# A change to a kernel

A Trainium2 kernel in Tile for eight cores. Each change is traced through the code before it is run; then its result is given, and at the end why.

## The inputs

From the reference program:

~~~python
D_MODEL = 1024
BATCH = 1
SEQ = 512
DEPTH = 1
HGRN_HEADS = 4
HGRN_HEAD_DIM = 128
HGRN_WIDTH = HGRN_HEADS * HGRN_HEAD_DIM
HGRN_CHUNK = 64
FOX_HEADS = 8
FOX_HEAD_DIM = 64
FOX_WIDTH = FOX_HEADS * FOX_HEAD_DIM
FOX_QBLOCK = 128
PEER_HEADS = 8
PEER_DK = 256
PEER_DK_HALF = PEER_DK // 2
N_KEYS = 128
N_EXPERTS = N_KEYS * N_KEYS
PEER_TOPK = 16
PEER_CHUNK = 128
RMS_EPS = 1e-6
_IN_SIZES = (HGRN_WIDTH, HGRN_WIDTH, HGRN_WIDTH, HGRN_WIDTH,
             FOX_WIDTH, FOX_WIDTH, FOX_WIDTH, FOX_HEADS,
             D_MODEL, D_MODEL)
IN_WIDTH = sum(_IN_SIZES)
IN_SPLITS = tuple(int(v) for v in np.cumsum(_IN_SIZES)[:-1])
kernel_name = "hgrn2_fox_gated_peer_block"
_drawn_inputs = setup_float32
def setup_float32(seed: int = 0) -> dict:
    key = jax.random.key(0)
    ks = jax.random.split(key, 16)
    f32 = jnp.float32
    nrm = lambda k, shape, s: jax.random.normal(k, shape, f32) * s
    return {
        "x": nrm(ks[0], (BATCH, SEQ, D_MODEL), 1.0),
        "norm_mix_w": 1.0 + nrm(ks[1], (DEPTH, D_MODEL), 0.02),
        "w_in": nrm(ks[2], (DEPTH, D_MODEL, IN_WIDTH), D_MODEL ** -0.5),
        "hgrn_lb_logits": nrm(ks[3], (DEPTH + 1, HGRN_WIDTH), 0.5),
        "hgrn_norm_w": 1.0 + nrm(ks[4], (DEPTH, HGRN_WIDTH), 0.02),
        "fox_f_bias": 2.0 + nrm(ks[5], (DEPTH, FOX_HEADS), 0.5),
        "w_branch_hgrn": nrm(ks[6], (DEPTH, HGRN_WIDTH, D_MODEL), HGRN_WIDTH ** -0.5),
        "w_branch_fox": nrm(ks[7], (DEPTH, FOX_WIDTH, D_MODEL), FOX_WIDTH ** -0.5),
        "w_out": nrm(ks[8], (DEPTH, D_MODEL, D_MODEL), D_MODEL ** -0.5),
        "norm_ffn_w": 1.0 + nrm(ks[9], (DEPTH, D_MODEL), 0.02),
        "peer_w_q": nrm(ks[10], (DEPTH, D_MODEL, PEER_HEADS * PEER_DK), D_MODEL ** -0.5),
        "peer_sub_keys": nrm(ks[11], (DEPTH, PEER_HEADS, 2, N_KEYS, PEER_DK_HALF), PEER_DK_HALF ** -0.5),
        "peer_u": nrm(ks[12], (DEPTH, N_EXPERTS, D_MODEL), D_MODEL ** -0.5),
        "peer_v": nrm(ks[13], (DEPTH, N_EXPERTS, D_MODEL), 0.5),
        "norm_final_w": 1.0 + nrm(ks[14], (D_MODEL,), 0.02),
    }
def setup_float32(seed=0):
    import zlib
    import numpy as np
    out = dict(_drawn_inputs(seed))
    spreads = {}
    factors = {'hgrn_norm_w': 3.012, 'norm_final_w': 2.874}
    for name, (base, spread) in spreads.items():
        noise = np.random.default_rng([zlib.crc32(name.encode()), seed]).standard_normal(out[name].shape)
        drawn = base * np.exp(spread * noise) if base else spread * noise
        out[name] = __import__('jax').numpy.asarray(drawn.astype(out[name].dtype))
    for name, factor in factors.items():
        out[name] = (out[name] * factor).astype(out[name].dtype)
    return out
def setup_inputs():
    return {k: jnp.asarray(v).astype(jnp.bfloat16) for k, v in setup_float32(0).items()}
~~~

## The kernel

This version passes the check below.

~~~python
import concourse.bass as bass
from concourse import mybir
from concourse.kernels.custom_comms.mesh import (
    tile_mesh_allgather_device,
    tile_mesh_alltoall_device,
    tile_mesh_einops_device,
    tile_mesh_reducescatter_device,
)
BF = mybir.dt.bfloat16
F32 = mybir.dt.float32
U32 = mybir.dt.uint32
A = mybir.AluOpType
AF = mybir.ActivationFunctionType
AX = mybir.AxisListType
RG = [list(range(8))]
ALL = ("core_a", "core_b", "hbm")
NQ = 4
def input_shard_spec():
    return {
        "hgrn_lb_logits": (None, ("core_a", "core_b")),
        "hgrn_norm_w": (None, ALL),
        "fox_f_bias": (None, ALL),
        "peer_w_q": (None, None, ALL),
        "peer_sub_keys": (None, ALL, None, None, None),
        "peer_u": (None, ALL, None),
        "peer_v": (None, ALL, None),
    }
def kernel(tc, ins, outs):
    nc = tc.nc
    V, S, G, PE, SP = nc.vector, nc.scalar, nc.gpsimd, nc.tensor, nc.sync
    pid = SP.partition_id()
    x = ins["x"]
    w_in = ins["w_in"]
    with (
        tc.sbuf_pool(name="keep", bufs=1) as keep,
        tc.psum_pool(name="ps", bufs=1) as ps,
    ):
        def bank(dt=F32, tag="mx"):
            n = 512 if dt == F32 else 1024
            return ps.tile([128, n], dt, tag=tag, name=tag, bufs={"mx": 4, "ut": 2, "v": 2}[tag])
        ident = keep.tile([128, 128], BF, name="ident")
        G.memset(ident[:], 1.0)
        G.affine_select(ident[:], ident[:], pattern=[[-1, 128]], compare_op=A.is_equal, fill=0.0, base=0, channel_multiplier=1)
        epst = keep.tile([128, 1], F32, name="epst")
        V.memset(epst[:], 1e-6)
        mhalf = keep.tile([128, 4], F32, name="mhalf")
        V.memset(mhalf[:], -0.5)
        peer_cm = tc.sbuf_pool(name="mixp", bufs=1)
        mp = peer_cm.__enter__()
        xt = [mp.tile([128, 1024], BF, name=f"x{i}", tag=f"x{i}") for i in range(4)]
        for i in range(4):
            (SP if i % 2 == 0 else S).dma_start(out=xt[i][:], in_=x[0, 128 * i:128 * i + 128, :])
        wnb = mp.tile([128, 1024], BF, name="wnb")
        S.dma_start(out=wnb[:], in_=ins["norm_mix_w"][0:1, :].partition_broadcast(128))
        wst = mp.tile([128, 8, 768], BF, name="wst")
        wv = mp.tile([128, 8, 192], BF, name="wv")
        wff = mp.tile([128, 8, 8], BF, name="wff")
        def wcols(off, n):
            return w_in[0, :, bass.ds(off, n)].rearrange("(k p) c -> p k c", p=128)
        head = (pid // 2) * 128
        par = (pid % 2) * 64
        SP.dma_start(out=wst[:, :, 0:128], in_=wcols(head + 512, 128))
        SP.dma_start(out=wst[:, :, 128:256], in_=wcols(head, 128))
        SP.dma_start(out=wst[:, :, 256:320], in_=wcols(pid * 64 + 2560, 64))
        SP.dma_start(out=wff[:, :, 0:1], in_=wcols(pid + 3584, 1))
        SP.dma_start(out=wst[:, :, 384:448], in_=wcols(pid * 64 + 2048, 64))
        SP.dma_start(out=wst[:, :, 448:512], in_=wcols(pid * 64 + 1536, 64))
        SP.dma_start(out=wv[:, :, 0:64], in_=wcols(head + 1088 - par, 64))
        SP.dma_start(out=wv[:, :, 64:128], in_=wcols(pid * 64 + 1024, 64))
        SP.dma_start(out=wv[:, :, 128:192], in_=wcols(pid * 64 + 3072, 64))
        SP.dma_start(out=wst[:, :, 512:640], in_=wcols(pid * 128 + 3592, 128))
        SP.dma_start(out=wst[:, :, 640:768], in_=wcols(pid * 128 + 4616, 128))
        lbt = mp.tile([128, 2], BF, name="lbt")
        G.dma_start(out=lbt[:], in_=ins["hgrn_lb_logits"].rearrange("a c -> c a"))
        nwt = mp.tile([128, 1], BF, name="nwt")
        G.dma_start(out=nwt[64:128, :], in_=ins["hgrn_norm_w"].rearrange("a c -> c a"))
        fbt = mp.tile([128, 1], BF, name="fbt")
        G.dma_start(out=fbt[64:65, :], in_=ins["fox_f_bias"][:, :])
        wab = mp.tile([128, 8, 1024], BF, name="wab")
        SP.dma_start(out=wab[0:64], in_=ins["w_branch_fox"][0].rearrange("(s p) n -> p s n", p=64))
        SP.dma_start(out=wab[64:128], in_=ins["w_branch_hgrn"][0].rearrange("(s p) n -> p s n", p=64))
        wout = mp.tile([128, 8, 1024], BF, name="wout")
        SP.dma_start(out=wout[:], in_=ins["w_out"][0].rearrange("(k p) n -> p k n", p=128))
        xown = mp.tile([64, 1024], BF, name="xown")
        SP.dma_start(out=xown[:], in_=x[0, bass.ds(pid * 64, 64), :])
        wfb = mp.tile([64, 1024], BF, name="wfb")
        SP.dma_start(out=wfb[:], in_=ins["norm_ffn_w"][0:1, :].partition_broadcast(64))
        wlb = keep.tile([64, 1024], BF, name="wlb")
        SP.dma_start(out=wlb[:], in_=ins["norm_final_w"][:].unsqueeze(0).partition_broadcast(64))
        wq = keep.tile([128, 8, 256], BF, name="wq")
        SP.dma_start(out=wq[:], in_=ins["peer_w_q"][0].rearrange("(k p) n -> p k n", p=128))
        keys = keep.tile([128, 2, 128], BF, name="keys")
        SP.dma_start(out=keys[:], in_=ins["peer_sub_keys"][0, 0].rearrange("a n d -> n a d"))
        ut = keep.tile([128, 8, 2048], BF, name="ut")
        us = []
        for e in range(16):
            u = keep.tile([128, 1024], BF, tag="us", name="us", bufs=8)
            SP.dma_start(out=u[:], in_=ins["peer_u"][0, 128 * e:128 * e + 128, :])
            us.append(u)
        hmask = mp.tile([128, 32], F32, name="hmask")
        G.memset(hmask[:], 1.0)
        for j in range(4):
            G.affine_select(hmask[32 * j:32 * j + 32, :], hmask[32 * j:32 * j + 32, :], pattern=[[1, 32]], compare_op=A.is_ge, fill=0.0, base=0, channel_multiplier=-1)
        fmask = mp.tile([128, 128], BF, name="fmask")
        G.memset(fmask[:], 0.0)
        G.affine_select(fmask[:], fmask[:], pattern=[[-1, 128]], compare_op=A.is_ge, fill=-1e30, base=0, channel_multiplier=1)
        ones = mp.tile([128, 512], BF, name="ones")
        G.memset(ones[:], 1.0)
        onef = mp.tile([128, 128], F32, name="onef")
        G.memset(onef[:], 1.0)
        vblk = mp.tile([128, 4, 4, 128], BF, name="vblk")
        G.memset(vblk[:], 0.0)
        stb = mp.tile([128, 4, 128], BF, name="stb")
        G.memset(stb[:], 0.0)
        xT = mp.tile([128, 8, 512], BF, name="xT")
        ssq = mp.tile([128, 4], F32, name="ssq")
        rst = mp.tile([128, 4], F32, name="rst")
        junk = mp.tile([128, 1024], BF, name="junk")
        for i in range(4):
            S.activation(junk[:], xt[i][:], AF.Square, accum_out=ssq[:, i:i + 1])
            V.tensor_scalar(rst[:, i:i + 1], ssq[:, i:i + 1], 1.0 / 1024, 1e-6, op0=A.mult, op1=A.add)
            G.tensor_tensor(rst[:, i:i + 1], rst[:, i:i + 1], mhalf[:, i:i + 1], op=A.pow)
            V.scalar_tensor_tensor(xt[i][:], xt[i][:], rst[:, i:i + 1], wnb[:], op0=A.mult, op1=A.mult)
            pt = bank(BF)
            for k in range(8):
                PE.transpose(pt[:, 128 * k:128 * k + 128], xt[i][:, 128 * k:128 * k + 128], ident[:])
            V.tensor_copy(xT[:, :, 128 * i:128 * i + 128], pt[:].rearrange("p (k t) -> p k t", k=8))
        def proj(lo, n):
            p = bank()
            for k in range(8):
                PE.matmul(p[0:n, :], lhsT=wst[:, k, lo:lo + n], rhs=xT[:, k, :], start=(k == 0), stop=(k == 7))
            return p
        lb = mp.tile([128, 4], F32, name="lb")
        V.tensor_tensor(lb[:, 0:1], lbt[:, 0:1], lbt[:, 1:2], op=A.subtract)
        S.activation(lb[:, 1:2], lb[:, 0:1], AF.Tanh, scale=0.5)
        V.tensor_scalar(lb[:, 2:3], lb[:, 1:2], 0.25, 0.75, op0=A.mult, op1=A.add)
        V.tensor_scalar(lb[:, 3:4], lb[:, 1:2], -0.25, 0.25, op0=A.mult, op1=A.add)
        lbA, lbB = lb[:, 2:3], lb[:, 3:4]
        nlbB = mp.tile([128, 1], F32, name="nlbB")
        V.tensor_scalar(nlbB[:], lbB, -1.0, None, op0=A.mult)
        thf = mp.tile([128, 512], F32, name="thf")
        pf = proj(0, 128)
        S.activation(thf[:], pf[:], AF.Tanh, scale=0.5)
        pq = proj(128, 128)
        sq = mp.tile([128, 512], BF, name="sq")
        S.activation(sq[:], pq[:], AF.Silu)
        kk = mp.tile([128, 512], BF, name="kk")
        V.tensor_scalar(kk[:], thf[:], nlbB[:], lbB, op0=A.mult, op1=A.add)
        pk = proj(256, 64)
        pff = bank()
        for k in range(8):
            PE.matmul(pff[64:65, :], lhsT=wff[:, k, 0:1], rhs=xT[:, k, :], start=(k == 0), stop=(k == 7))
        fk = mp.tile([64, 512], BF, name="fk")
        S.copy(fk[:], pk[0:64, :])
        zf = mp.tile([128, 4, 512], F32, name="zf")
        V.tensor_scalar(zf[64:65, 0, :], pff[64:65, :], fbt[64:65, :], None, op0=A.add)
        pqg = proj(384, 128)
        fq = mp.tile([64, 512], BF, name="fq")
        S.mul(fq[:], pqg[0:64, :], 0.125)
        sg = mp.tile([128, 512], BF, name="sg")
        S.activation(sg[64:128, :], pqg[64:128, :], AF.Silu)
        vh = mp.tile([128, 4, 128], BF, name="vh")
        vf = mp.tile([128, 4, 64], BF, name="vf")
        for i2 in range(2):
            pv = bank()
            for i in (2 * i2, 2 * i2 + 1):
                o = 192 * (i % 2)
                for k in range(8):
                    PE.matmul(pv[:, o:o + 192], lhsT=xT[:, k, 128 * i:128 * i + 128], rhs=wv[:, k, :], start=(k == 0), stop=(k == 7))
            pv3 = pv[:, 0:384].rearrange("p (i c) -> p i c", i=2)
            S.copy(vh[:, 2 * i2:2 * i2 + 2, :], pv3[:, :, 0:128])
            V.tensor_copy(vf[:, 2 * i2:2 * i2 + 2, :], pv3[:, :, 128:192])
        for j in range(4):
            G.tensor_copy(vblk[32 * j:32 * j + 32, :, j, :], vh[32 * j:32 * j + 32, :, :])
        gab = mp.tile([128, 8, 2, 64], BF, name="gab")
        for g in range(2):
            pg = proj(512 + 128 * g, 128)
            S.activation(gab[:, :, g, :], pg[:].rearrange("p (s t) -> p s t", s=8), AF.Tanh, scale=0.5)
        gr = mp.tile([128, 8, 2, 64], BF, name="gr")
        tile_mesh_alltoall_device(tc, gr[:].rearrange("p s g t -> p s (g t)"), gab[:].rearrange("p s g t -> p s (g t)"), replica_groups=RG)
        lf = mp.tile([128, 512], F32, name="lf", tag="x0")
        S.activation(lf[:], thf[:], AF.Ln, bias=lbA, scale=lbB)
        L = mp.tile([128, 16, 32], F32, name="L", tag="x1")
        V.tensor_tensor_scan(L[:].rearrange("p c t -> p (c t)"), ones[:], lf[:], 0.0, op0=A.mult, op1=A.add)
        Lr = mp.tile([128, 16, 32], F32, name="Lr", tag="x2")
        V.tensor_tensor(Lr[:], L[:], L[:, :, 15:16].to_broadcast([128, 16, 32]), op=A.subtract)
        Lr2 = Lr[:].rearrange("p c t -> p (c t)")
        eq = mp.tile([128, 512], BF, name="eq")
        S.activation(eq[:], Lr2, AF.Exp)
        ek = mp.tile([128, 512], BF, name="ek")
        S.activation(ek[:], Lr2, AF.Exp, scale=-1.0)
        qd = mp.tile([128, 512], BF, name="qd")
        V.tensor_tensor(qd[:], sq[:], eq[:], op=A.mult)
        kd = mp.tile([128, 512], BF, name="kd")
        V.tensor_tensor(kd[:], kk[:], ek[:], op=A.mult)
        Fc = mp.tile([128, 15], F32, name="Fc")
        V.tensor_tensor(Fc[:].unsqueeze(2), L[:, 1:16, 15:16], L[:, 0:15, 15:16], op=A.subtract)
        S.activation(Fc[:], Fc[:], AF.Exp)
        ptk = bank(BF)
        for i in range(4):
            PE.transpose(ptk[:, 128 * i:128 * i + 128], kd[:, 128 * i:128 * i + 128], ident[:])
        kdn = mp.tile([128, 512], BF, name="kdn")
        V.tensor_copy(kdn[:], ptk[:, 0:512])
        psc = bank()
        for i in range(4):
            PE.matmul(psc[:, 128 * i:128 * i + 128], lhsT=kd[:, 128 * i:128 * i + 128], rhs=qd[:, 128 * i:128 * i + 128], start=True, stop=True)
        psc3 = psc[:].rearrange("p (i t) -> p i t", i=4)
        for j in range(4):
            r = slice(32 * j, 32 * j + 32)
            V.tensor_tensor(stb[r, :, 32 * j:32 * j + 32], psc3[r, :, 32 * j:32 * j + 32], hmask[r, :].unsqueeze(1).to_broadcast([32, 4, 32]), op=A.mult)
        Q = [None] * 16
        R = [None] * 16
        for i in range(4):
            pkv = bank()
            PE.matmul(pkv[:], lhsT=kdn[:, 128 * i:128 * i + 128], rhs=vblk[:, i].rearrange("p j v -> p (j v)"), start=True, stop=True)
            for j in range(4):
                c = 4 * i + j
                if c == 15:
                    break
                Q[c] = mp.tile([128, 128], F32, tag="Q", name="Q", bufs=3)
                if c == 0:
                    V.tensor_copy(Q[c][:], pkv[:, 0:128])
                else:
                    V.scalar_tensor_tensor(Q[c][:], Q[c - 1][:], Fc[:, c - 1:c], pkv[:, 128 * j:128 * j + 128], op0=A.mult, op1=A.add)
                R[c + 1] = mp.tile([128, 128], BF, tag="R", name="R", bufs=15)
                S.mul(R[c + 1][:], Q[c][:], Fc[:, c:c + 1])
        po = bank()
        for i in range(4):
            PE.matmul(po[:, 128 * i:128 * i + 128], lhsT=vh[:, i, :], rhs=stb[:, i, :], start=True, stop=False)
            for j in range(4):
                c = 4 * i + j
                if c:
                    PE.matmul(po[:, 32 * c:32 * c + 32], lhsT=R[c][:], rhs=qd[:, 32 * c:32 * c + 32], start=False, stop=(j == 3))
        osq = mp.tile([128, 512], BF, name="osq")
        S.activation(osq[:], po[:], AF.Square)
        pss = bank()
        PE.matmul(pss[:], lhsT=ones[:, 0:128], rhs=osq[:], start=True, stop=True)
        orr = mp.tile([128, 512], F32, name="orr")
        S.activation(orr[64:128], pss[64:128, :], AF.Ln, bias=epst[64:128, :], scale=1.0 / 128)
        S.activation(orr[64:128], orr[64:128], AF.Exp, scale=-0.5)
        ab = mp.tile([128, 8, 64], BF, name="ab")
        ab2 = ab[:].rearrange("p s t -> p (s t)")
        ot = mp.tile([128, 512], F32, name="ot")
        V.tensor_tensor(ot[64:128], po[64:128, :], orr[64:128], op=A.mult)
        V.scalar_tensor_tensor(ab2[64:128], ot[64:128], nwt[64:128, :], sg[64:128, :], op0=A.mult, op1=A.mult)
        z = zf[64:65]
        V.tensor_scalar(z[:, 1, :], z[:, 0, :], -1.0, None, op0=A.mult)
        V.tensor_tensor(z[:, 1, :], z[:, 0, :], z[:, 1, :], op=A.max)
        S.activation(z[:, 1, :], z[:, 1, :], AF.Exp, scale=-1.0)
        S.activation(z[:, 1, :], z[:, 1, :], AF.Ln, bias=1.0)
        V.scalar_tensor_tensor(z[:, 2, :], z[:, 0, :], 0.0, z[:, 1, :], op0=A.min, op1=A.subtract)
        V.tensor_tensor_scan(z[:, 3, :], ones[64:65, :], z[:, 2, :], 0.0, op0=A.mult, op1=A.add)
        pcb = bank()
        PE.matmul(pcb[:], lhsT=onef[64:65, :], rhs=z[:, 3, :], start=True, stop=True)
        cb = mp.tile([128, 512], F32, name="cb", tag="x3")
        S.copy(cb[:], pcb[:])
        mxs = mp.tile([128, 12], F32, name="mxs")
        PT = mp.tile([128, 10, 128], BF, name="PT")
        first = [0, 4, 7, 9]
        for i in range(4):
            n = 128 * (i + 1)
            pS = bank()
            PE.matmul(pS[:, 0:n], lhsT=fq[:, 128 * i:n], rhs=fk[:, 0:n], start=True, stop=False)
            PE.matmul(pS[:, n - 128:n], lhsT=ident[:], rhs=fmask[:], start=False, stop=True)
            sc = mp.tile([128, 512], F32, tag="sc", name="sc", bufs=2)
            V.tensor_tensor(sc[:, 0:n], pS[:, 0:n], cb[:, 0:n], op=A.subtract)
            V.tensor_reduce(mxs[:, i:i + 1], sc[:, 0:n], axis=AX.X, op=A.max, negate=True)
            P = mp.tile([128, 512], BF, tag="P", name="P", bufs=2)
            S.activation(P[:, 0:n], sc[:, 0:n], AF.Exp, bias=mxs[:, i:i + 1], accum_out=mxs[:, 4 + i:5 + i])
            V.reciprocal(mxs[:, 8 + i:9 + i], mxs[:, 4 + i:5 + i])
            V.tensor_scalar(P[:, 0:n], P[:, 0:n], mxs[:, 8 + i:9 + i], None, op0=A.mult)
            ptp = bank(BF)
            for j in range(i + 1):
                PE.transpose(ptp[:, 128 * j:128 * j + 128], P[:, 128 * j:128 * j + 128], ident[:])
            for j in range(i + 1):
                V.tensor_copy(PT[:, first[j] + i - j, :], ptp[:, 128 * j:128 * j + 128])
        pob = bank()
        for j in range(4):
            PE.matmul(pob[0:64, 128 * j:512], lhsT=vf[:, j, :], rhs=PT[:, first[j]:first[j] + 4 - j, :].rearrange("p i t -> p (i t)"), start=(j == 0), stop=(j == 3))
        S.copy(ab2[0:64], pob[0:64, :])
        rab = mp.tile([128, 8, 64], BF, name="rab")
        tile_mesh_alltoall_device(tc, rab[:], ab[:], replica_groups=RG)
        pa, pb = bank(), bank()
        for k in range(8):
            for s in range(8):
                PE.matmul(pa[:, 64 * k:64 * k + 64], lhsT=wab[64:128, s, 128 * k:128 * k + 128], rhs=rab[64:128, s, :], start=(s == 0), stop=(s == 7))
            for s in range(8):
                PE.matmul(pb[:, 64 * k:64 * k + 64], lhsT=wab[0:64, s, 128 * k:128 * k + 128], rhs=rab[0:64, s, :], start=(s == 0), stop=(s == 7))
        m1 = mp.tile([128, 8, 64], BF, name="m1")
        m2 = mp.tile([128, 8, 64], BF, name="m2")
        for hh in range(2):
            ks = slice(4 * hh, 4 * hh + 4)
            cs = slice(256 * hh, 256 * hh + 256)
            V.scalar_tensor_tensor(m1[:, ks, :], gr[:, ks, 0, :], 1.0, pa[:, cs].rearrange("p (k t) -> p k t", k=4), op0=A.add, op1=A.mult)
            V.scalar_tensor_tensor(m2[:, ks, :], gr[:, ks, 1, :], 1.0, pb[:, cs].rearrange("p (k t) -> p k t", k=4), op0=A.add, op1=A.mult)
            V.tensor_tensor(m1[:, ks, :], m1[:, ks, :], m2[:, ks, :], op=A.add)
        h2 = keep.tile([64, 1024], F32, name="h2")
        ph = [bank(), bank()]
        for hh in range(2):
            for k in range(8):
                PE.matmul(ph[hh][0:64, :], lhsT=m1[:, k, :], rhs=wout[:, k, 512 * hh:512 * hh + 512], start=(k == 0), stop=(k == 7))
            V.scalar_tensor_tensor(h2[:, 512 * hh:512 * hh + 512], ph[hh][0:64, :], 0.5, xown[:, 512 * hh:512 * hh + 512], op0=A.mult, op1=A.add)
        st2 = keep.tile([64, 4], F32, name="st2")
        S.activation(junk[0:64, :], h2[:], AF.Square, accum_out=st2[:, 0:1])
        V.tensor_scalar(st2[:, 1:2], st2[:, 0:1], 1.0 / 1024, 1e-6, op0=A.mult, op1=A.add)
        G.tensor_tensor(st2[:, 1:2], st2[:, 1:2], mhalf[0:64, 0:1], op=A.pow)
        xn2 = mp.tile([64, 1024], BF, name="xn2")
        V.scalar_tensor_tensor(xn2[:], h2[:], st2[:, 1:2], wfb[:], op0=A.mult, op1=A.mult)
        pt2 = bank(BF)
        for k in range(8):
            PE.transpose(pt2[:, 64 * k:64 * k + 64], xn2[:, 128 * k:128 * k + 128], ident[0:64, 0:64])
        x2s = mp.tile([128, 512], BF, name="x2s")
        V.tensor_copy(x2s[:], pt2[:, 0:512])
        x2 = keep.tile([128, 8, 512], BF, name="x2")
        tile_mesh_allgather_device(tc, x2[:].rearrange("p k (r t) -> p k r t", r=8), x2s[:].rearrange("p (k t) -> p k t", k=8), "R p k t -> S p k R t", replica_groups=RG)
        ptq = [bank(BF, "ut"), bank(BF, "ut")]
        wqT = keep.tile([128, 2, 1024], BF, name="wqT")
        for p in range(2):
            for k in range(8):
                PE.transpose(ptq[p][:, 128 * k:128 * k + 128], wq[:, k, 128 * p:128 * p + 128], ident[:])
            S.copy(wqT[:, p, :], ptq[p][:])
        pkT = bank(BF, "ut")
        keyT = keep.tile([128, 2, 128], BF, name="keyT")
        for p in range(2):
            PE.transpose(pkT[:, 128 * p:128 * p + 128], keys[:, p, :], ident[:])
        V.tensor_copy(keyT[:].rearrange("p a n -> p (a n)"), pkT[:, 0:256])
        wsc = keep.tile([128, 8, 256], BF, name="wsc")
        for k2 in range(4):
            pw = bank(F32, "ut")
            for kk2 in range(2):
                k = 2 * k2 + kk2
                for p in range(2):
                    PE.matmul(pw[:, 256 * kk2 + 128 * p:256 * kk2 + 128 * p + 128], lhsT=wqT[:, p, 128 * k:128 * k + 128], rhs=keyT[:, p, :], start=True, stop=True)
            S.copy(wsc[:, 2 * k2:2 * k2 + 2, :].rearrange("p k n -> p (k n)"), pw[:])
        for e in range(16):
            pu = bank(BF, "ut")
            for k in range(8):
                PE.transpose(pu[:, 128 * k:128 * k + 128], us[e][:, 128 * k:128 * k + 128], ident[:])
            pu3 = pu[:].rearrange("p (k n) -> p k n", k=8)
            V.tensor_copy(ut[:, 0:4, 128 * e:128 * e + 128], pu3[:, 0:4, :])
            S.copy(ut[:, 4:8, 128 * e:128 * e + 128], pu3[:, 4:8, :])
        peer_cm.__exit__(None, None, None)
        with tc.sbuf_pool(name="peer", bufs=1, reuse_waits="tile") as pp:
            iot = pp.tile([128, 128, 16], BF, name="iot")
            G.iota(iot[:], pattern=[[1, 128], [0, 16]], base=0, channel_multiplier=0, allow_small_or_imprecise_dtypes=True)
            iob = pp.tile([128, 16], F32, name="iob")
            G.iota(iob[:], pattern=[[1, 16]], base=0, channel_multiplier=0, allow_small_or_imprecise_dtypes=True)
            vt = pp.tile([128, 16, 1024], BF, name="vt")
            for e4 in range(4):
                SP.dma_start(out=vt[:, 4 * e4:4 * e4 + 4, :], in_=ins["peer_v"][0, 512 * e4:512 * e4 + 512, :].rearrange("(a p) d -> p a d", p=128))
            cidx = [None] * NQ
            def topk(q):
                pss2 = bank(F32, "ut")
                for k in range(8):
                    PE.matmul(pss2[:, 0:256], lhsT=x2[:, k, q::4], rhs=wsc[:, k, :], start=(k == 0), stop=(k == 7))
                s0 = pp.tile([128, 2, 128], F32, tag="s0", name="s0", bufs=2)
                S.copy(s0[:].rearrange("p a n -> p (a n)"), pss2[:, 0:256])
                s1 = pp.tile([128, 2, 128], F32, tag="s1", name="s1", bufs=1)
                vv = pp.tile([128, 2, 16], F32, tag="vv", name="vv", bufs=2)
                ix = pp.tile([128, 2, 16], U32, tag="ix", name="ix", bufs=2)
                for p in range(2):
                    V.max(vv[:, p, 0:8], s0[:, p, :])
                    V.max_index(ix[:, p, 0:8], vv[:, p, 0:8], s0[:, p, :])
                    V.match_replace(s1[:, p, :], vv[:, p, 0:8], s0[:, p, :], -3e38)
                    V.max(vv[:, p, 8:16], s1[:, p, :])
                    V.max_index(ix[:, p, 8:16], vv[:, p, 8:16], s1[:, p, :])
                ixf = pp.tile([128, 2, 16], BF, tag="ixf", name="ixf", bufs=2)
                V.tensor_copy(ixf[:], ix[:])
                ca = pp.tile([128, 16, 16], F32, tag="ca", name="ca", bufs=1)
                V.tensor_tensor(ca[:], vv[:, 0, :].unsqueeze(2).to_broadcast([128, 16, 16]), vv[:, 1:2, :].to_broadcast([128, 16, 16]), op=A.add)
                ca2 = ca[:].rearrange("p a b -> p (a b)")
                cb2 = pp.tile([128, 256], F32, tag="cb2", name="cb2", bufs=1)
                tv = pp.tile([128, 16], F32, tag="tv", name="tv", bufs=2)
                ti = pp.tile([128, 16], U32, tag="ti", name="ti", bufs=2)
                V.max(tv[:, 0:8], ca2)
                V.max_index(ti[:, 0:8], tv[:, 0:8], ca2)
                V.match_replace(cb2[:], tv[:, 0:8], ca2, -3e38)
                V.max(tv[:, 8:16], cb2[:])
                V.max_index(ti[:, 8:16], tv[:, 8:16], cb2[:])
                jk = pp.tile([128, 2, 16], U32, tag="jk", name="jk", bufs=2)
                V.tensor_scalar(jk[:, 0, :], ti[:], 4, None, op0=A.logical_shift_right)
                V.tensor_scalar(jk[:, 1, :], ti[:], 15, None, op0=A.bitwise_and)
                eqt = pp.tile([128, 2, 16, 16], BF, tag="eqt", name="eqt", bufs=1)
                V.tensor_tensor(eqt[:], jk[:].unsqueeze(3).to_broadcast([128, 2, 16, 16]), iob[:].unsqueeze(1).unsqueeze(1).to_broadcast([128, 2, 16, 16]), op=A.is_equal)
                V.tensor_tensor(eqt[:], eqt[:], ixf[:].unsqueeze(2).to_broadcast([128, 2, 16, 16]), op=A.mult)
                co = pp.tile([128, 3, 16], BF, tag="co", name="co", bufs=2)
                with nc.allow_low_precision(reason="exact small integers, one nonzero term each"):
                    V.tensor_reduce(co[:, 0:2, :], eqt[:], axis=AX.X, op=A.add)
                gt = pp.tile([128, 3, 16], F32, tag="gt", name="gt", bufs=2)
                gs = pp.tile([128, 2], F32, tag="gs", name="gs", bufs=2)
                V.tensor_scalar(gt[:, 0, :], tv[:], tv[:, 0:1], None, op0=A.subtract)
                S.activation(gt[:, 0, :], gt[:, 0, :], AF.Tanh, scale=0.5)
                V.tensor_scalar(gt[:, 1, :], gt[:, 0, :], -1.0, 1.0, op0=A.mult, op1=A.add)
                V.reciprocal(gt[:, 1, :], gt[:, 1, :])
                V.scalar_tensor_tensor(gt[:, 2, :], gt[:, 0, :], 1.0, gt[:, 1, :], op0=A.add, op1=A.mult)
                V.tensor_reduce(gs[:, 0:1], gt[:, 2, :], axis=AX.X, op=A.add)
                V.reciprocal(gs[:, 1:2], gs[:, 0:1])
                V.tensor_scalar(co[:, 2, :], gt[:, 2, :], gs[:, 1:2], None, op0=A.mult)
                rc = pp.tile([16, 8, 48], BF, tag="rc", name="rc", bufs=2)
                tile_mesh_einops_device(tc, rc[:], co[:].rearrange("p a b -> p (a b)"), rearrange="R (S i) c -> S i R c", replica_groups=RG, stream="idx")
                cidx[q] = rc
            grt = [None] * NQ
            def gates(q):
                rc = cidx[q]
                rt = pp.tile([16, 3, 128], BF, tag="rt", name="rt", bufs=2)
                V.tensor_copy(rt[:].rearrange("p v (r k) -> p r v k", r=8), rc[:].rearrange("p r (v k) -> p r v k", v=3))
                pti = bank(BF, "ut")
                for v in range(3):
                    PE.transpose(pti[:, 16 * v:16 * v + 16], rt[:, v, :], ident[0:16, 0:16])
                it = pp.tile([128, 3, 16], BF, tag="it", name="it", bufs=2)
                V.tensor_copy(it[:].rearrange("p v i -> p (v i)"), pti[:, 0:48])
                oq = pp.tile([128, 128, 16], BF, tag="oq", name="oq", bufs=2)
                op_ = pp.tile([128, 128, 16], BF, tag="op", name="op", bufs=2)
                V.tensor_tensor(oq[:], iot[:], it[:, 1:2, :].to_broadcast([128, 128, 16]), op=A.is_equal)
                V.tensor_tensor(op_[:], iot[:], it[:, 0:1, :].to_broadcast([128, 128, 16]), op=A.is_equal)
                V.tensor_tensor(op_[:], op_[:], it[:, 2:3, :].to_broadcast([128, 128, 16]), op=A.mult)
                gsd = pp.tile([128, 8, 16, 16], BF, tag="gsd", name="gsd", bufs=2)
                for t4 in range(4):
                    pg = bank(F32, "ut")
                    for t in range(4):
                        i = 4 * t4 + t
                        PE.matmul(pg[:, 128 * t:128 * t + 128], lhsT=oq[:, :, i], rhs=op_[:, :, i], start=True, stop=True)
                    S.copy(gsd[:, :, :, 4 * t4:4 * t4 + 4].rearrange("p s a t -> p (s a) t"), pg[:].rearrange("p (t e) -> p e t", t=4))
                gq = pp.tile([128, 8, 256], BF, tag="gq", name="gq", bufs=NQ)
                tile_mesh_alltoall_device(tc, gq[:], gsd[:].rearrange("p s a t -> p s (a t)"), replica_groups=RG, stream="g")
                grt[q] = gq
            at = pp.tile([128, 16, 4, 128], BF, name="at", tag="at")
            def upart(es):
                for e in es:
                    pu = bank()
                    for k in range(8):
                        PE.matmul(pu[:], lhsT=ut[:, k, 128 * e:128 * e + 128], rhs=x2[:, k, :], start=(k == 0), stop=(k == 7))
                    S.activation(at[:, e].rearrange("p q m -> p m q"), pu[:].rearrange("p (m q) -> p m q", q=4), AF.Gelu)
            yr = pp.tile([64, 1024], BF, name="yr")
            def vpart(q):
                wt = pp.tile([128, 16, 8, 16], BF, tag="wt", name="wt", bufs=2)
                V.tensor_tensor(wt[:], at[:, :, q, :].rearrange("p a (r t) -> p a r t", r=8), grt[q][:].rearrange("p r (a t) -> p a r t", a=16), op=A.mult)
                ys = pp.tile([128, 1024], BF, tag="ys", name="ys", bufs=2)
                for hh in range(2):
                    py = bank(F32, "v")
                    for e in range(16):
                        PE.matmul(py[:], lhsT=wt[:, e].rearrange("p r t -> p (r t)"), rhs=vt[:, e, 512 * hh:512 * hh + 512], start=(e == 0), stop=(e == 15))
                    (S.copy if hh == 0 else V.tensor_copy)(ys[:, 512 * hh:512 * hh + 512], py[:])
                tile_mesh_reducescatter_device(tc, yr[q::4, :], ys[:], "R (S t) n -> S t n", replica_groups=RG)
            for q in range(NQ):
                topk(q)
                upart(range(4 * q, 4 * q + 4))
                if q:
                    gates(q - 1)
            gates(NQ - 1)
            for q in range(NQ):
                vpart(q)
            V.tensor_tensor(h2[:], h2[:], yr[:], op=A.add)
            jk2 = pp.tile([64, 1024], BF, name="jk2")
            S.activation(jk2[:], h2[:], AF.Square, accum_out=st2[:, 2:3])
            V.tensor_scalar(st2[:, 3:4], st2[:, 2:3], 1.0 / 1024, 1e-6, op0=A.mult, op1=A.add)
            G.tensor_tensor(st2[:, 3:4], st2[:, 3:4], mhalf[0:64, 0:1], op=A.pow)
            yo = pp.tile([64, 1024], BF, name="yo")
            V.scalar_tensor_tensor(yo[:], h2[:], st2[:, 3:4], wlb[:], op0=A.mult, op1=A.mult)
            ya = pp.tile([64, 8, 1024], BF, name="ya", tag="at")
            tile_mesh_allgather_device(tc, ya[:], yo[:], "R p f -> S p R f", replica_groups=RG)
            SP.dma_start(out=outs[0][0].rearrange("(r p) d -> p r d", r=8), in_=ya[:])
~~~

## The check

Each version is built for the chip and then run in the instruction-level simulator with its race detector on. The run must end, and the outputs must be finite and agree with the reference within bounds. A version can fail by a data race, a semaphore race, a deadlock, NaN or inf, wrong values, a read of memory that it has not written, or a refusal by the build. The simulator fills memory that was never written with NaN and refuses most reads of bytes that still belong to an earlier tile. Tile gives a tile its slot at its first write; tiles of one tag take their slots in the order in which the code first writes them, while other ready work may be reordered; a deadlock over slots is found when the kernel is built.

## Change 1, to the kernel above

~~~diff
--- before.py
+++ after.py
@@ -30,6 +30,8 @@
     V, S, G, PE, SP = nc.vector, nc.scalar, nc.gpsimd, nc.tensor, nc.sync
     pid = SP.partition_id()
     x = ins["x"]
+    def after_dep(inst, before):
+        tc.add_manual_dep(inst.ins, before.ins.name, mybir.DependencyInfo(mybir.DependencyClass.Sync, mybir.DependencyReason.DATA))
     w_in = ins["w_in"]
     with (
         tc.sbuf_pool(name="keep", bufs=1) as keep,
@@ -43,6 +45,10 @@
         G.affine_select(ident[:], ident[:], pattern=[[-1, 128]], compare_op=A.is_equal, fill=0.0, base=0, channel_multiplier=1)
         epst = keep.tile([128, 1], F32, name="epst")
         V.memset(epst[:], 1e-6)
+        blk = keep.tile([128, 128], F32, name="blk")
+        G.memset(blk[:], 1.0)
+        G.affine_select(blk[:].rearrange("p (g j) -> p g j", j=8), blk[:].rearrange("p (g j) -> p g j", j=8), pattern=[[-8, 16], [0, 8]], compare_op=A.is_ge, fill=0.0, base=0, channel_multiplier=1)
+        G.affine_select(blk[:].rearrange("p (g j) -> p g j", j=8), blk[:].rearrange("p (g j) -> p g j", j=8), pattern=[[8, 16], [0, 8]], compare_op=A.is_ge, fill=0.0, base=7, channel_multiplier=-1)
         mhalf = keep.tile([128, 4], F32, name="mhalf")
         V.memset(mhalf[:], -0.5)
         peer_cm = tc.sbuf_pool(name="mixp", bufs=1)
@@ -82,11 +88,13 @@
         wout = mp.tile([128, 8, 1024], BF, name="wout")
         SP.dma_start(out=wout[:], in_=ins["w_out"][0].rearrange("(k p) n -> p k n", p=128))
         xown = mp.tile([64, 1024], BF, name="xown")
-        SP.dma_start(out=xown[:], in_=x[0, bass.ds(pid * 64, 64), :])
+        for q in range(NQ):
+            SP.dma_start(out=xown[q::4, :], in_=x[0, bass.ds(pid * 64 + 16 * q, 16), :])
         wfb = mp.tile([64, 1024], BF, name="wfb")
         SP.dma_start(out=wfb[:], in_=ins["norm_ffn_w"][0:1, :].partition_broadcast(64))
-        wlb = keep.tile([64, 1024], BF, name="wlb")
-        SP.dma_start(out=wlb[:], in_=ins["norm_final_w"][:].unsqueeze(0).partition_broadcast(64))
+        wlb = keep.tile([128, 128], BF, name="wlb")
+        for t in range(16):
+            S.dma_start(out=wlb[8 * t:8 * t + 8, :], in_=ins["norm_final_w"].rearrange("(b n) -> b n", b=8))
         wq = keep.tile([128, 8, 256], BF, name="wq")
         SP.dma_start(out=wq[:], in_=ins["peer_w_q"][0].rearrange("(k p) n -> p k n", p=128))
         keys = keep.tile([128, 2, 128], BF, name="keys")
@@ -158,7 +166,7 @@
         fq = mp.tile([64, 512], BF, name="fq")
         S.mul(fq[:], pqg[0:64, :], 0.125)
         sg = mp.tile([128, 512], BF, name="sg")
-        S.activation(sg[64:128, :], pqg[64:128, :], AF.Silu)
+        S.activation(sg[64:128, :].rearrange("p (s t q) -> p s q t", s=8, q=4), pqg[64:128, :].rearrange("p (s q t) -> p s q t", s=8, q=4), AF.Silu)
         vh = mp.tile([128, 4, 128], BF, name="vh")
         vf = mp.tile([128, 4, 64], BF, name="vf")
         for i2 in range(2):
@@ -175,7 +183,7 @@
         gab = mp.tile([128, 8, 2, 64], BF, name="gab")
         for g in range(2):
             pg = proj(512 + 128 * g, 128)
-            S.activation(gab[:, :, g, :], pg[:].rearrange("p (s t) -> p s t", s=8), AF.Tanh, scale=0.5)
+            S.activation(gab[:, :, g, :].rearrange("p s (t q) -> p s q t", q=4), pg[:].rearrange("p (s q t) -> p s q t", s=8, q=4), AF.Tanh, scale=0.5)
         gr = mp.tile([128, 8, 2, 64], BF, name="gr")
         tile_mesh_alltoall_device(tc, gr[:].rearrange("p s g t -> p s (g t)"), gab[:].rearrange("p s g t -> p s (g t)"), replica_groups=RG)
         lf = mp.tile([128, 512], F32, name="lf", tag="x0")
@@ -239,10 +247,12 @@
         S.activation(orr[64:128], pss[64:128, :], AF.Ln, bias=epst[64:128, :], scale=1.0 / 128)
         S.activation(orr[64:128], orr[64:128], AF.Exp, scale=-0.5)
         ab = mp.tile([128, 8, 64], BF, name="ab")
-        ab2 = ab[:].rearrange("p s t -> p (s t)")
+        ab4 = ab[:].rearrange("p s (t q) -> p s q t", q=4)
+        def perm(ap):
+            return ap.rearrange("p (s q t) -> p s q t", s=8, q=4)
         ot = mp.tile([128, 512], F32, name="ot")
-        V.tensor_tensor(ot[64:128], po[64:128, :], orr[64:128], op=A.mult)
-        V.scalar_tensor_tensor(ab2[64:128], ot[64:128], nwt[64:128, :], sg[64:128, :], op0=A.mult, op1=A.mult)
+        V.tensor_tensor(ot[64:128].rearrange("p (s t q) -> p s q t", s=8, q=4), perm(po[64:128, :]), perm(orr[64:128]), op=A.mult)
+        V.scalar_tensor_tensor(ab[64:128].rearrange("p s t -> p (s t)"), ot[64:128], nwt[64:128, :], sg[64:128, :], op0=A.mult, op1=A.mult)
         z = zf[64:65]
         V.tensor_scalar(z[:, 1, :], z[:, 0, :], -1.0, None, op0=A.mult)
         V.tensor_tensor(z[:, 1, :], z[:, 0, :], z[:, 1, :], op=A.max)
@@ -250,7 +260,7 @@
         S.activation(z[:, 1, :], z[:, 1, :], AF.Ln, bias=1.0)
         V.scalar_tensor_tensor(z[:, 2, :], z[:, 0, :], 0.0, z[:, 1, :], op0=A.min, op1=A.subtract)
         V.tensor_tensor_scan(z[:, 3, :], ones[64:65, :], z[:, 2, :], 0.0, op0=A.mult, op1=A.add)
-        pcb = bank()
+        pcb = bank(F32, "v")
         PE.matmul(pcb[:], lhsT=onef[64:65, :], rhs=z[:, 3, :], start=True, stop=True)
         cb = mp.tile([128, 512], F32, name="cb", tag="x3")
         S.copy(cb[:], pcb[:])
@@ -259,7 +269,7 @@
         first = [0, 4, 7, 9]
         for i in range(4):
             n = 128 * (i + 1)
-            pS = bank()
+            pS = bank(F32, "v")
             PE.matmul(pS[:, 0:n], lhsT=fq[:, 128 * i:n], rhs=fk[:, 0:n], start=True, stop=False)
             PE.matmul(pS[:, n - 128:n], lhsT=ident[:], rhs=fmask[:], start=False, stop=True)
             sc = mp.tile([128, 512], F32, tag="sc", name="sc", bufs=2)
@@ -269,15 +279,15 @@
             S.activation(P[:, 0:n], sc[:, 0:n], AF.Exp, bias=mxs[:, i:i + 1], accum_out=mxs[:, 4 + i:5 + i])
             V.reciprocal(mxs[:, 8 + i:9 + i], mxs[:, 4 + i:5 + i])
             V.tensor_scalar(P[:, 0:n], P[:, 0:n], mxs[:, 8 + i:9 + i], None, op0=A.mult)
-            ptp = bank(BF)
+            ptp = bank(BF, "v")
             for j in range(i + 1):
                 PE.transpose(ptp[:, 128 * j:128 * j + 128], P[:, 128 * j:128 * j + 128], ident[:])
             for j in range(i + 1):
                 V.tensor_copy(PT[:, first[j] + i - j, :], ptp[:, 128 * j:128 * j + 128])
-        pob = bank()
+        pob = bank(F32, "v")
         for j in range(4):
             PE.matmul(pob[0:64, 128 * j:512], lhsT=vf[:, j, :], rhs=PT[:, first[j]:first[j] + 4 - j, :].rearrange("p i t -> p (i t)"), start=(j == 0), stop=(j == 3))
-        S.copy(ab2[0:64], pob[0:64, :])
+        S.copy(ab4[0:64], perm(pob[0:64, :]))
         rab = mp.tile([128, 8, 64], BF, name="rab")
         tile_mesh_alltoall_device(tc, rab[:], ab[:], replica_groups=RG)
         pa, pb = bank(), bank()
@@ -304,6 +314,7 @@
         S.activation(junk[0:64, :], h2[:], AF.Square, accum_out=st2[:, 0:1])
         V.tensor_scalar(st2[:, 1:2], st2[:, 0:1], 1.0 / 1024, 1e-6, op0=A.mult, op1=A.add)
         G.tensor_tensor(st2[:, 1:2], st2[:, 1:2], mhalf[0:64, 0:1], op=A.pow)
+        h2c = [keep.tile([128, 128], F32, name=f"h2c{q}") for q in range(NQ)]
         xn2 = mp.tile([64, 1024], BF, name="xn2")
         V.scalar_tensor_tensor(xn2[:], h2[:], st2[:, 1:2], wfb[:], op0=A.mult, op1=A.mult)
         pt2 = bank(BF)
@@ -345,16 +356,24 @@
             G.iota(iot[:], pattern=[[1, 128], [0, 16]], base=0, channel_multiplier=0, allow_small_or_imprecise_dtypes=True)
             iob = pp.tile([128, 16], F32, name="iob")
             G.iota(iob[:], pattern=[[1, 16]], base=0, channel_multiplier=0, allow_small_or_imprecise_dtypes=True)
+            s0a = pp.tile([128, NQ, 256], F32, name="s0a")
+            for q2 in range(2):
+                pss2 = bank()
+                for q in (2 * q2, 2 * q2 + 1):
+                    for k in range(8):
+                        mm = PE.matmul(pss2[:, 256 * (q % 2):256 * (q % 2) + 256], lhsT=x2[:, k, q::4], rhs=wsc[:, k, :], start=(k == 0), stop=(k == 7))
+                        first_mm = mm if q + k == 0 else first_mm
+                S.copy(s0a[:, 2 * q2:2 * q2 + 2, :].rearrange("p a n -> p (a n)"), pss2[:])
             vt = pp.tile([128, 16, 1024], BF, name="vt")
             for e4 in range(4):
-                SP.dma_start(out=vt[:, 4 * e4:4 * e4 + 4, :], in_=ins["peer_v"][0, 512 * e4:512 * e4 + 512, :].rearrange("(a p) d -> p a d", p=128))
+                d = SP.dma_start(out=vt[:, 4 * e4:4 * e4 + 4, :], in_=ins["peer_v"][0, 512 * e4:512 * e4 + 512, :].rearrange("(a p) d -> p a d", p=128))
+                after_dep(d, first_mm)
+            for q in range(NQ):
+                d = S.dma_start(out=h2c[q][:].rearrange("(t b) n -> t b n", b=8), in_=h2[q::4, :].rearrange("t (b n) -> t b n", b=8))
+                after_dep(d, first_mm)
             cidx = [None] * NQ
             def topk(q):
-                pss2 = bank(F32, "ut")
-                for k in range(8):
-                    PE.matmul(pss2[:, 0:256], lhsT=x2[:, k, q::4], rhs=wsc[:, k, :], start=(k == 0), stop=(k == 7))
-                s0 = pp.tile([128, 2, 128], F32, tag="s0", name="s0", bufs=2)
-                S.copy(s0[:].rearrange("p a n -> p (a n)"), pss2[:, 0:256])
+                s0 = s0a[:, q].rearrange("p (a n) -> p a n", a=2)
                 s1 = pp.tile([128, 2, 128], F32, tag="s1", name="s1", bufs=1)
                 vv = pp.tile([128, 2, 16], F32, tag="vv", name="vv", bufs=2)
                 ix = pp.tile([128, 2, 16], U32, tag="ix", name="ix", bufs=2)
@@ -431,32 +450,55 @@
                     for k in range(8):
                         PE.matmul(pu[:], lhsT=ut[:, k, 128 * e:128 * e + 128], rhs=x2[:, k, :], start=(k == 0), stop=(k == 7))
                     S.activation(at[:, e].rearrange("p q m -> p m q"), pu[:].rearrange("p (m q) -> p m q", q=4), AF.Gelu)
-            yr = pp.tile([64, 1024], BF, name="yr")
-            def vpart(q):
+            def weigh(q):
                 wt = pp.tile([128, 16, 8, 16], BF, tag="wt", name="wt", bufs=2)
                 V.tensor_tensor(wt[:], at[:, :, q, :].rearrange("p a (r t) -> p a r t", r=8), grt[q][:].rearrange("p r (a t) -> p a r t", a=16), op=A.mult)
+                return wt
+            def vpart(q, wt):
                 ys = pp.tile([128, 1024], BF, tag="ys", name="ys", bufs=2)
                 for hh in range(2):
                     py = bank(F32, "v")
                     for e in range(16):
                         PE.matmul(py[:], lhsT=wt[:, e].rearrange("p r t -> p (r t)"), rhs=vt[:, e, 512 * hh:512 * hh + 512], start=(e == 0), stop=(e == 15))
                     (S.copy if hh == 0 else V.tensor_copy)(ys[:, 512 * hh:512 * hh + 512], py[:])
-                tile_mesh_reducescatter_device(tc, yr[q::4, :], ys[:], "R (S t) n -> S t n", replica_groups=RG)
-            for q in range(NQ):
-                topk(q)
-                upart(range(4 * q, 4 * q + 4))
-                if q:
-                    gates(q - 1)
-            gates(NQ - 1)
-            for q in range(NQ):
-                vpart(q)
-            V.tensor_tensor(h2[:], h2[:], yr[:], op=A.add)
-            jk2 = pp.tile([64, 1024], BF, name="jk2")
-            S.activation(jk2[:], h2[:], AF.Square, accum_out=st2[:, 2:3])
-            V.tensor_scalar(st2[:, 3:4], st2[:, 2:3], 1.0 / 1024, 1e-6, op0=A.mult, op1=A.add)
-            G.tensor_tensor(st2[:, 3:4], st2[:, 3:4], mhalf[0:64, 0:1], op=A.pow)
-            yo = pp.tile([64, 1024], BF, name="yo")
-            V.scalar_tensor_tensor(yo[:], h2[:], st2[:, 3:4], wlb[:], op0=A.mult, op1=A.mult)
-            ya = pp.tile([64, 8, 1024], BF, name="ya", tag="at")
-            tile_mesh_allgather_device(tc, ya[:], yo[:], "R p f -> S p R f", replica_groups=RG)
-            SP.dma_start(out=outs[0][0].rearrange("(r p) d -> p r d", r=8), in_=ya[:])
+                yr = pp.tile([128, 128], BF, tag="yr", name="yr", bufs=2)
+                tile_mesh_reducescatter_device(tc, yr[:], ys[:], "R (S t) (b n) -> S (t b) n", {"b": 8}, replica_groups=RG)
+                return yr
+            def finish(q, yr):
+                V.tensor_tensor(h2c[q][:], h2c[q][:], yr[:], op=A.add)
+                jk2 = pp.tile([128, 128], BF, tag="jk2", name="jk2", bufs=2)
+                st3 = pp.tile([128, 3], F32, tag="st3", name="st3", bufs=2)
+                S.activation(jk2[:], h2c[q][:], AF.Square, accum_out=st3[:, 0:1])
+                prs = bank()
+                PE.matmul(prs[:, 0:1], lhsT=blk[:], rhs=st3[:, 0:1], start=True, stop=True)
+                V.tensor_scalar(st3[:, 1:2], prs[:, 0:1], 1.0 / 1024, 1e-6, op0=A.mult, op1=A.add)
+                G.tensor_tensor(st3[:, 2:3], st3[:, 1:2], mhalf[:, 0:1], op=A.pow)
+                yo = pp.tile([128, 128], BF, tag="yo", name="yo", bufs=2)
+                V.scalar_tensor_tensor(yo[:], h2c[q][:], st3[:, 2:3], wlb[:], op0=A.mult, op1=A.mult)
+                ya = pp.tile([128, 8, 128], BF, tag="ya", name="ya", bufs=2)
+                tile_mesh_allgather_device(tc, ya[:], yo[:], "R p f -> S p R f", replica_groups=RG, stream="ag")
+                SP.dma_start(out=outs[0][0].rearrange("(r q t) (b n) -> q (t b) r n", r=8, q=4, b=8)[q], in_=ya[:])
+            ys = [None] * NQ
+            topk(0)
+            upart(range(0, 5))
+            topk(1)
+            gates(0)
+            upart(range(5, 10))
+            topk(2)
+            gates(1)
+            upart(range(10, 16))
+            w0 = weigh(0)
+            topk(3)
+            y0 = vpart(0, w0)
+            gates(2)
+            w1 = weigh(1)
+            y1 = vpart(1, w1)
+            gates(3)
+            w2 = weigh(2)
+            y2 = vpart(2, w2)
+            finish(0, y0)
+            w3 = weigh(3)
+            finish(1, y1)
+            y3 = vpart(3, w3)
+            finish(2, y2)
+            finish(3, y3)
~~~

### Trace

1. Hunks in order.
- `after_dep`: a helper that records a Sync edge.
- `blk`: [128,128] F32 in `keep`, one memset and two selects.
- `xown`: four DMAs with row step 4.
- `wlb`: becomes [128,128], 16 DMAs on the ACT queue.
- `sg`, `gab`, `ot`, `ab4`: token permutation inside each 64-block.
- `pcb`, `pS`, `ptp`, `pob`: moved from PSUM tag `mx` to `v`.
- `h2c`: four [128,128] F32 tiles in `keep`.
- `s0a`: scores for all q at once, `pss2` on `mx`, two q per bank.
- `vt` and `h2c` DMAs: tied to `first_mm`.
- `topk`: reads `s0a`.
- `vpart` split into `weigh` and `vpart`; `yr` is [128,128], bufs 2.
- `finish`: per-q norm, gather on stream `ag` and store; a new call order.

2. Does `blk` give groups of eight? The first select keeps p - 8g >= 0 and the second keeps 8g + 7 - p >= 0. For g=0, p is 0..7; for g=7, 56..63; for g=15, 120..127. The matrix is symmetric block diagonal, so `lhsT=blk` sums the eight partitions 8t..8t+7 into each of them.

3. Is the permutation the same everywhere? `xown[q::4]` takes x rows 64pid+16q.., so local row 4t+q is token 16q+t.
   - `gab` writes "(t q)" from "(s q t)": position 4t+q gets token 16q+t.
   - `sg` and `ot` use "(s t q) -> p s q t" outputs with "(s q t)" inputs: the same map, and they meet in `scalar_tensor_tensor`, whose flat output fills `ab` in that order.
   - `ab4` with `perm(pob)` does the same for partitions 0..63.
   All halves of the mix agree, for t=0 q=3 (row 3, token 48) and for t=15 q=3 (row 63, token 63) alike. The attention and scan run before this, in the original order.

4. Are these operands legal? Each has partition plus three free dims (s 8, q 4, t 16). The TENSOR_TENSOR layout has three 3-D patterns, and `ot` has one PSUM input, `po`, with `orr` in SBUF. Both start at partition 64. The ACT writes go to SBUF, so the 4-byte PSUM write rule is not touched.

5. Attention banks on `v`, two slots. First writes: `pcb`, `pS0`, `ptp0`, `pS1`, `ptp1`, ... `ptp3`, `pob`. `pS1` needs the slot of `pS0`, released by the `sc` subtract; `ptp1` needs that of `ptp0`, released by the PT copies. Neither release waits on a later tile. BF banks hold 1024 elements, 2 KiB, so each is one bank. `py` comes afterwards in the tag.

6. Scores: `pss2` holds q=0 in columns 0..255 and q=1 in 256..511. The second group's start clears written-bits over the bank but not data (Trainium skill, PSUM page). Group 0 is already finished in TensorE order, so nothing accumulates onto it afterwards. The copy fills `s0a[:, 0:2]`, then `s0a[:, 2:4]`. `first_mm` is assigned at q=0, k=0 before its other use. `topk(q)` reads `s0a[:, q]` as [128,2,128], all written.

7. The `h2c` DMA: the destination is `h2c[q][:].rearrange("(t b) n -> t b n", b=8)`, the source `h2[q::4, :]` as t, b, n. The source steps partitions only in dim 0. The destination as written steps eight partitions in dim 0 and one in dim 1. The skill's DMA page warns that a non-leading SBUF dim which steps whole partitions builds and mis-addresses. Does that bite here? The dims t and b are exactly adjacent: 16 steps of 8 rows with 8 steps of 1 row are one run of 128 rows, so the pattern folds to [row,128],[1,128] if the lowering folds adjacent dims. The printed lines do not show whether it does. Unfolded, partition 8t would take 1024 elements running past a 512-byte row, and partitions 8t+1.. would stay NaN. This remains an open risk. With flat addressing, h2c[8t+b, n] is h2[4t+q, 128b+n].

8. Who writes what `finish` reads? `yr` comes from "R (S t) (b n) -> S (t b) n": `ys` row 16S+t, column 128b+n goes to partition 8t+b, matching `h2c`. `wlb` partition 8t+b holds chunk b of `norm_final_w`, all 128 rows covered by t=0..15. `st3` column 0 comes from `accum_out`, column 1 from V, column 2 from G, all before their reads. G reads no PSUM; V reads `prs`. The matmul is F32 by F32 with N=1 and writes one fp32 column.

9. Output: "(r q t) (b n) -> q (t b) r n" has t step 1024 and b step 128 with b=8, so (t b) merges to step 128, count 128. Index q gives [128,8,128], the shape of `ya`. Token 64r+16q+t is what step 3 requires; the four stores cover disjoint rows.

10. Slots for `yr`, bufs 2. First writes are y0, y1, y2, y3. The code writes y2 in `vpart(2, w2)` before `finish(0, y0)`, which releases y0. Is that a cycle? The add in `finish(0)` needs only y0 and `h2c[0]`; it does not need y2. Other ready work may be moved ahead, so the add can go first and free the slot. y3 likewise waits on `finish(1)`'s add, already earlier in the code. The gather of `finish` has its own stream `ag`, and the release of y0 does not need that gather. No cycle is printed.

11. Other tags. `wt`: w2 needs w0, whose reads are in `vpart(0)`, earlier. `rc`: rc2 needs `gates(0)`, earlier; rc3 needs `gates(1)`, earlier. `gq` has four slots. `upart` ranges 0..4, 5..9 and 10..15 cover all 16 e before `weigh(0)`. `prs` follows all `upart` banks on `mx`.

12. `after_dep`: a vt or h2c DMA waits for the first score matmul, which depends on `x2` and `wsc`, neither of which depends on `vt` or `h2c`. No loop, in either direction of the edge. Omitting `reason` is visible, but the printed lines do not show whether it is required.

13. Space, `keep`: ident 256, blk 512, wlb 256, wq 4096, keys 512, ut 32768, us 16384, h2 4096, h2c 2048, x2 8192, wqT 4096, keyT 512, wsc 4096, small about 100: about 77,920. The mixp tiles come to about 132,350 plus roughly 320 of small ones. Total about 210,600 against about 212,800 usable. Growth is 512 + 2048 - 1792 = 768, which leaves over 2 KiB. Any SBUF the mesh helpers take is not printed. The peer pool is about 125,000 against about 135,000.

14. Weighing. Permutation, slots, banks and output indices close. The riskiest new access is the `h2c` destination of step 7; it is closed only by the adjacency of t and b in "(t b) n -> t b n", which makes one plain run of 128 partitions. Failing that, unwritten `h2c` bytes or wrong values would come first. The tight space and the unseen helper signatures are lesser doubts. The forecast is a pass.

Verdict before the run: it passes the check (chance of passing: 66 in 100).

### Result

The version read memory that it had not written, or went out of bounds.

~~~text
concourse.bass_interp.WorkerFailure: Worker process crashed during simulation: 1 (exit code 1), 2 (exit code 1), 3 (exit code 1), 4 (exit code 1), 5 (exit code 1), 6 (exit code 1), 7 (exit code 1), 8 (exit code 1)
Worker 1 raised ValueError: h2c0_814: access pattern [[1024, 16], [1, 1024]] at element offset 0, with 4-byte elements, spans bytes [0, 4096) of each partition, counted from the tensor's first byte there, but the tensor's bytes there are [0, 512). On trn2 a run past the end does not wrap into the next partition: it lands on whatever is allocated after the tensor in the same one. Keep the access inside the tensor, or allocate one tensor that covers the whole range
(The other workers' errors are in this exception's `raised`, and on stderr.)
~~~

## Trying a fix

Step 7 found this fault: `h2c0` is written with [[1024, 16], [1, 1024]], 4096 bytes on each of 16 partitions that hold 512. A repair must reach the 128 partitions through dim 0 alone: one DMA per b, from `h2[q::4, ...]` into `h2c[q][b::8, :]`.

~~~diff
--- before.py
+++ after.py
@@ -370,6 +370,7 @@
                 after_dep(d, first_mm)
             for q in range(NQ):
-                d = S.dma_start(out=h2c[q][:].rearrange("(t b) n -> t b n", b=8), in_=h2[q::4, :].rearrange("t (b n) -> t b n", b=8))
-                after_dep(d, first_mm)
+                for b in range(8):
+                    d = S.dma_start(out=h2c[q][b::8, :], in_=h2[q::4, 128 * b:128 * b + 128])
+                    after_dep(d, first_mm)
             cidx = [None] * NQ
             def topk(q):
~~~

Each DMA moves 16 rows of 128 elements, with partitions only in dim 0 on both sides, so every run stays within 512 bytes. The eight values of b fill all 128 rows of each `h2c[q]`, in the layout of `yr`. The count rises from 4 DMAs to 32 and space is unchanged. The main risk is a second fault after this point: the reduce-scatter's "(t b) n" destination splits partitions inside a helper that is not printed, and the gathers on `ag` have not run yet. Chance of passing: 77 in 100.

The patched version passed the check.

The pass confirms that eight DMAs per q, with partitions only in dim 0 on each side, fill `h2c`. It also shows that the reduce-scatter into `yr` and the gathers on `ag`, the risks of the forecast, pass the check. The patch cures the fault and keeps the whole change; it gives up only the single DMA per q, 32 in place of 4. The patched version was not run on a chip.

## Why change 1 failed

The Trainium skill's DMA page gives the rule that decides the case: the DGE takes the partition from dim 0 only and applies later steps inside that partition's row. So b moves along the row, never to another partition. It is b and n that fold into one run, because b's step of 128 continues n's count of 128.

Before the change nothing split a row of `h2` over partitions: `V.tensor_tensor(h2[:], h2[:], yr[:], op=A.add)` took `h2` and `yr` in one [64,1024] layout, and no DMA reshaped them.

A chip would be harmed too: the DMA page records such SBUF patterns as running and putting data in unrelated bytes, measured on trn2. Seven of every eight partitions of `h2c` would lack their values.

The trace in hindsight. Step 7 found the line, the right warning and the overrun, then set "exactly adjacent" against them and left only an open risk; step 14 called the access closed by that adjacency. Adjacent in flat numbering is not one dim. The split "(t b) n -> t b n" exists to match a source whose t is the partition and whose b lies in the free dim, so the source cannot fold t with b. The warned pattern, `(k p) f -> p k f`, likewise has a later dim that steps whole partitions.

Step 7 also left the outcome to an unseen lowering, though the page's rule could be applied to the pattern as written, whose dim 1 steps whole partitions.

Steps 2, 3, 8 and 9, on the groups of `blk`, the permutation, the layout of `yr` and the output indices, hold.

To carry over. When a DMA reshapes an SBUF tile so that partitions are split over two dims, read the partition from dim 0 alone and compare the remaining run with the tile's bytes per partition; adjacency of the two dims in flat order is no defence.
